# A change to a kernel

A Trainium2 kernel in Tile for eight cores. Each change is traced through the code before it is run; then its result is given, and at the end why.

## The inputs

From the reference program:

~~~python
D_MODEL = 2048
BATCH = 1
SEQ = 256
DEPTH = 1
N_MIXERS = 2
EPS = 1e-6
ML_HEADS = 8
ML_DQK = 128
ML_DV = 256
ML_CHUNK = 64
GATE_CAP = 15.0
SW_HEADS = 32
SW_KV_HEADS = 4
SW_HEAD_DIM = 64
SW_WINDOW = 128
SW_BLOCK = 128
D_FF = 5632
CONV_WIDTH = 3
kernel_name = "hybrid_mlstm_swa_convffn_adaln"
_drawn_inputs = setup_float32
def setup_float32(seed: int = 0) -> dict:
    key = jax.random.key(0)
    ks = jax.random.split(key, 24)
    D, F = D_MODEL, D_FF
    H = ML_HEADS
    ml_in = 2 * H * ML_DQK + 2 * H * ML_DV + 2 * H
    sw_in = (SW_HEADS + 2 * SW_KV_HEADS) * SW_HEAD_DIM
    def nrm(k, shape, scale):
        return jax.random.normal(k, shape, jnp.float32) * scale
    f_bias = jnp.linspace(3.0, 6.0, H, dtype=jnp.float32)
    gate_bias = jnp.concatenate([nrm(ks[4], (H,), 0.1), f_bias + nrm(ks[5], (H,), 0.1)])
    return {
        "x": nrm(ks[0], (BATCH, SEQ, D), 1.0),
        "c": nrm(ks[1], (BATCH, D), 1.0),
        "l0_w_mod": nrm(ks[2], (D, 6 * D), 0.5 * D ** -0.5),
        "l0_b_mod": nrm(ks[3], (6 * D,), 0.01),
        "l0_w_in": nrm(ks[6], (D, ml_in), D ** -0.5),
        "l0_gate_bias": gate_bias,
        "l0_h_norm": 1.0 + nrm(ks[7], (H * ML_DV,), 0.02),
        "l0_w_out": nrm(ks[8], (H * ML_DV, D), (H * ML_DV) ** -0.5),
        "l0_w_up": nrm(ks[9], (D, 2 * F), D ** -0.5),
        "l0_conv_w": nrm(ks[10], (CONV_WIDTH, 2 * F), CONV_WIDTH ** -0.5),
        "l0_conv_b": nrm(ks[11], (2 * F,), 0.01),
        "l0_w_down": nrm(ks[12], (F, D), F ** -0.5),
        "l1_w_mod": nrm(ks[13], (D, 6 * D), 0.5 * D ** -0.5),
        "l1_b_mod": nrm(ks[14], (6 * D,), 0.01),
        "l1_w_qkv": nrm(ks[15], (D, sw_in), D ** -0.5),
        "l1_q_norm": 1.0 + nrm(ks[16], (SW_HEAD_DIM,), 0.02),
        "l1_k_norm": 1.0 + nrm(ks[17], (SW_HEAD_DIM,), 0.02),
        "l1_sinks": nrm(ks[18], (SW_HEADS,), 1.0),
        "l1_w_out": nrm(ks[19], (SW_HEADS * SW_HEAD_DIM, D), (SW_HEADS * SW_HEAD_DIM) ** -0.5),
        "l1_w_up": nrm(ks[20], (D, 2 * F), D ** -0.5),
        "l1_conv_w": nrm(ks[21], (CONV_WIDTH, 2 * F), CONV_WIDTH ** -0.5),
        "l1_conv_b": nrm(ks[22], (2 * F,), 0.01),
        "l1_w_down": nrm(ks[23], (F, D), F ** -0.5),
    }
def setup_float32(seed=0):
    import zlib
    import numpy as np
    out = dict(_drawn_inputs(seed))
    spreads = {}
    factors = {'l0_b_mod': 4.938, 'l0_h_norm': 78.974, 'l0_conv_b': 87.613}
    for name, (base, spread) in spreads.items():
        noise = np.random.default_rng([zlib.crc32(name.encode()), seed]).standard_normal(out[name].shape)
        drawn = base * np.exp(spread * noise) if base else spread * noise
        out[name] = __import__('jax').numpy.asarray(drawn.astype(out[name].dtype))
    for name, factor in factors.items():
        out[name] = (out[name] * factor).astype(out[name].dtype)
    return out
def setup_inputs():
    return {k: jnp.asarray(v).astype(jnp.bfloat16) for k, v in setup_float32(0).items()}
~~~

## The kernel

This version passes the check below.

~~~python
import concourse.bass as bass
import concourse.tile as tile
from concourse import mybir
from concourse.libnrt import PhysicalAddress, get_dma_mask_from_physical, logical_to_physical_core_id
from concourse.masks import make_identity
BF = mybir.dt.bfloat16
F32 = mybir.dt.float32
ACT = mybir.ActivationFunctionType
ALU = mybir.AluOpType
D = 2048
S = 256
NH = 8
DK = 128
DV = 256
FF = 5632
FC = FF // 8
KT = D // 128
EPS = 1e-6
CAP = 15.0
GROUPS = [list(range(8))]
def input_shard_spec():
    return {}
def kernel(tc, ins, outs):
    nc = tc.nc
    with nc.allow_non_contiguous_dma(reason="per-core column slices"), nc.allow_low_precision(
        reason="bf16 operands"
    ):
        _body(tc, nc, ins, outs[0])
def _body(tc, nc, ins, out):
    x_d = ins["x"]
    w_mod = ins["l0_w_mod"]
    w_in = ins["l0_w_in"]
    w_out = ins["l0_w_out"]
    w_up = ins["l0_w_up"]
    w_down = ins["l0_w_down"]
    pe, act, dve, pool, sp = nc.tensor, nc.scalar, nc.vector, nc.gpsimd, nc.sync
    ET = mybir.EngineType
    with (
        tc.sbuf_pool(name="per", bufs=1) as per,
        tc.sbuf_pool(name="wk", bufs=2) as wk,
        tc.sbuf_pool(name="wmp", bufs=3) as wmp,
        tc.psum_pool(name="pm", bufs=5) as pm,
        tc.psum_pool(name="pt", bufs=3) as pt,
        tc.manual_schedule(engines={ET.PE, ET.Activation, ET.DVE, ET.Pool, ET.SP}),
    ):
        def P(shape, dt, name):
            return per.tile(shape, dt, name=name)
        ev0 = P([128, 8, 4], F32, "ev0")
        ev1 = [P([128, 8, 2, 128], BF, f"ev1_{h}") for h in range(2)]
        UC = [128, 129]
        NU = [2 * c + 2 for c in UC]
        ev2 = [P([128, 8, NU[h]], BF, f"ev2_{h}") for h in range(2)]
        PIECES = [(0, 0, 256), (1, 0, 192), (1, 192, 64)]
        ev3 = [P([128, 8, n], BF, f"ev3_{i}") for i, (_, _, n) in enumerate(PIECES)]
        ev4 = [P([128, 8, 256], BF, f"ev4_{t}") for t in range(2)]
        qkx = P([128, 3, S], BF, "qkx")
        shared = [ev0, qkx, *ev1, *ev2, *ev3, *ev4]
        history = []
        last = [4]
        def load(dst, src, depth=4):
            depth = last[0] = max(depth, last[0] - 1)
            i = sp.dma_start(out=dst, in_=src)
            if len(history) >= depth:
                tc.add_manual_dep(i.ins, history[-depth], mybir.DependencyInfo(
                    mybir.DependencyClass.Sync, mybir.DependencyReason.DATA), reason="bounded load queue")
            history.append(i.ins.name)
        c16 = P([16, 128], BF, "c16")
        act.dma_start(out=c16[:], in_=ins["c"][0, :].rearrange("(k p) -> k p", p=128))
        xr = per.tile([128, 2, D], BF, name="xr", tag="big8")
        def load_x(t):
            for h in range(2):
                load(xr[:, t, h * 1024:(h + 1) * 1024], x_d[0, t * 128:(t + 1) * 128, h * 1024:(h + 1) * 1024])
        load_x(0)
        load_x(1)
        pid = nc.partition_id(engines=[ET.SP, ET.Pool, ET.DVE])
        act.preload_act_table_set("natural_log_exp_and_others")
        wmod_v = w_mod.rearrange("(k p) (s n) -> p k s n", p=128, s=6)
        def load_mod(seg, step=4, depth=None):
            w = wmp.tile([128, KT, 256], BF, name=f"wm{seg}", tag="wm")
            k = 0
            while k < KT:
                n = KT - k if KT - k == 4 else step
                load(w[:, k:k + n, :], wmod_v[:, k:k + n, seg, bass.ds(pid * 256, 256)], depth or {4: 4, 2: 5}[step])
                k += n
            return w
        wsc1 = load_mod(1)
        wsh1 = load_mod(0)
        idb = P([128, 128], BF, "idb")
        make_identity(nc, idb[:])
        st = P([14, 128], BF, "st")
        pool.dma_start(out=st[0:12, :], in_=ins["l0_b_mod"].rearrange("(s n) -> s n", s=6)[:, bass.ds(pid * 256, 256)]
                       .rearrange("s (j p) -> s j p", p=128))
        pool.dma_start(out=st[12:14, :], in_=ins["l0_h_norm"][bass.ds(pid * 256, 256)].rearrange("(j p) -> j p", p=128))
        gb = P([128, 2], BF, "gb")
        pool.dma_start(out=gb[:], in_=ins["l0_gate_bias"].rearrange("(a h) -> a h", h=8)[:, bass.ds(pid, 1)]
                       .rearrange("a h -> (a h)").partition_broadcast(128))
        xs = P([128, 2, 256], BF, "xs")
        for t in range(2):
            pool.tensor_copy(xs[:, t, :], xr[:, t, bass.ds(pid * 256, 256)])
        epst = P([128, 1], F32, "epst")
        dve.memset(epst[:], EPS)
        idf = P([128, 128], F32, "idf")
        make_identity(nc, idf[:])
        maskT = P([128, 128], BF, "maskT")
        dve.memset(maskT[:], 0.0)
        pool.affine_select(out=maskT[:], in_=maskT[:], compare_op=ALU.is_ge, fill=-30000.0,
                           base=0, pattern=[[1, 128]], channel_multiplier=-1)
        tri = P([128, 128], F32, "tri")
        dve.memset(tri[:], 1.0)
        pool.affine_select(out=tri[:], in_=tri[:], compare_op=ALU.is_ge, fill=0.0,
                           base=0, pattern=[[1, 128]], channel_multiplier=-1)
        zer = P([128, 512], BF, "zer")
        dve.memset(zer[:], 0.0)
        win_v = w_in.rearrange("(k p) n -> p k n", p=128)
        win = per.tile([128, KT * 784], BF, name="win", tag="win")
        wg = win[:, 0:KT * 16].rearrange("p (k n) -> p k n", k=KT)
        wqk = win[:, KT * 16:KT * 272].rearrange("p (k n) -> p k n", k=KT)
        wv = win[:, KT * 272:KT * 528].rearrange("p (k n) -> p k n", k=KT)
        wo = win[:, KT * 528:KT * 784].rearrange("p (k n) -> p k n", k=KT)
        load(wg[:], win_v[:, :, 6144:6160])
        qk0 = (pid // 2) * 256 + (pid % 2) * 1024
        for k in range(0, KT, 2):
            load(wqk[:, k:k + 2, :], win_v[:, k:k + 2, bass.ds(qk0, 256)], 7)
        for k in range(0, KT, 4):
            load(wv[:, k:k + 4, :], win_v[:, k:k + 4, bass.ds(2048 + pid * 256, 256)])
        for k in range(0, KT, 4):
            load(wo[:, k:k + 4, :], win_v[:, k:k + 4, bass.ds(4096 + pid * 256, 256)])
        wout = P([128, KT, 256], BF, "wout")
        wout_v = w_out.rearrange("(k p) n -> p k n", p=128)
        for k, n in ((0, 3), (3, 3), (6, 3), (9, 3), (12, 4)):
            load(wout[:, k:k + n, :], wout_v[:, k:k + n, bass.ds(pid * 256, 256)], 5)
        wmg1 = load_mod(2, 2)
        wsc2 = load_mod(4, 4, 9)
        wsh2 = load_mod(3, 2)
        wu = P([128, 2, KT, 512], BF, "wu")
        wuc = P([128, 2, KT, 256], BF, "wuc")
        wup_v = w_up.rearrange("(k p) (a n) -> p k a n", p=128, a=2)
        for c in range(3):
            for a in range(2):
                n = 4 if c or a else 2
                for k in range(0, KT, n):
                    dst = wu[:, a, k:k + n, c * 256:(c + 1) * 256] if c < 2 else wuc[:, a, k:k + n, :]
                    load(dst, wup_v[:, k:k + n, a, bass.ds(pid * FC + min(c * 256, FC - 256), 256)], 4 if n == 4 else 5)
        wd = per.tile([128, 6, D], BF, name="wd", tag="win")
        wmg2 = load_mod(5)
        for k in range(6):
            lo = 64 if k == 5 else 0
            for h in range(1 if lo else 2):
                w = D if lo else D // 2
                load(wd[lo:128, k, h * w:(h + 1) * w],
                     w_down[bass.ds(pid * FC + k * 128, 128 - lo), h * w:(h + 1) * w])
        v1 = P([128, 2, 256], BF, "v1")
        aT = P([128, 6, S], BF, "aT")
        onesb = P([128, 1], BF, "onesb")
        onesf = P([128, 128], F32, "onesf")
        negf = P([1, 128], BF, "negf")
        with tc.collective(replica_groups=GROUPS, shared_outs=[b[:] for b in shared], sems=14) as cc:
            sems = list(cc.sems)
            def exchange(dst, src, pattern, rearrange=False):
                sem = sems.pop(0)
                kw = dict(rearrange=pattern) if rearrange else dict(repeat=pattern)
                cc.remote_dma_broadcast_einops(dst, src, remote_sem=sem, **kw)
                cc.wait_inc(sem, 16, acquire=[dst])
            def point_to_point(target, dst, src, engines):
                sem = sems.pop(0)
                for arm in tc.SwitchCoreId([ET.Pool], n=512):
                    rank = arm.logical % 8
                    to = logical_to_physical_core_id(arm.logical - rank + target(rank), arm.node_id_4, trn_type="TRN2")
                    mask, n = 0, 0
                    for e in range(16):
                        if n < engines and get_dma_mask_from_physical(arm.pa.phys, to) >> e & 1:
                            mask, n = mask | 1 << e, n + 1
                    assert n == engines
                    pa = PhysicalAddress.from_phys(to, node_id=arm.node_id_4)
                    cc.remote_dma(dst(rank), src(rank), remote_sem=sem, pid=pa.pnc, routing_id=pa.rid, dma_engine_mask=mask)
                return sem
            pc = pt.tile([128, 16], BF, name="pc", tag="t")
            pe.transpose(pc[:], c16[:], idb[0:16, 0:16])
            ce = wk.tile([128, 16], F32, name="ce")
            act.activation(ce[:], pc[:], ACT.Exp, scale=-1.0)
            dve.tensor_scalar(ce[:], ce[:], 1.0, None, ALU.add)
            dve.reciprocal(ce[:], ce[:])
            sc = P([128, 16], BF, "sc")
            scf = P([128, 16], F32, "scf")
            dve.tensor_tensor(scf[:], ce[:], pc[:], ALU.mult)
            dve.tensor_copy(sc[:], scf[:])
            dve.memset(onesf[:], 1.0)
            dve.memset(onesb[:], 1.0)
            dve.memset(negf[:], -1.0)
            dve.memset(aT[0:64, 5, :], 0.0)
            xnT = P([128, KT, S], BF, "xnT")
            def warm(n):
                pw = pt.tile([128, 512], F32, name="pw", tag="t")
                for _ in range(n):
                    pe.matmul(pw[:], idb[:], zer[:], start=True, stop=True)
            def gemv_start(w):
                ps = [pt.tile([128, 1], F32, name="pg", tag="t") for _ in range(2)]
                for g in range(4):
                    gemv_part(ps, w, g)
                return ps
            def gemv_part(ps, w, g):
                for j in range(2):
                    for k in range(4 * g, 4 * g + 4):
                        pe.matmul(ps[j][:], w[:, k, j * 128:(j + 1) * 128], sc[:, k:k + 1], start=k == 0, stop=k == KT - 1)
            def gemv_end(ps, dst, seg):
                for j in range(2):
                    b = cols[:, seg * 2 + j:seg * 2 + j + 1]
                    if j:
                        act.activation(dst[:, j:j + 1], ps[j][:], ACT.Identity, bias=b)
                    else:
                        dve.tensor_scalar(dst[:, j:j + 1], ps[j][:], b, None, ALU.add)
            def gemv(w, dst, seg):
                gemv_end(gemv_start(w), dst, seg)
            def squares(t):
                ss = wk.tile([128, 2], F32, name="ss")
                for h in range(2):
                    junk = xnT[:, 12:16, :].rearrange("p k t -> p (k t)")
                    act.activation(junk, xr[:, t, h * 1024:(h + 1) * 1024], ACT.Square, accum_out=ss[:, h:h + 1])
                return ss
            def root(ss):
                s1 = wk.tile([128, 1], F32, name="s1")
                dve.tensor_tensor(s1[:], ss[:, 0:1], ss[:, 1:2], ALU.add)
                act.activation(s1[:], s1[:], ACT.Ln, scale=1.0 / D, bias=epst[:])
                act.activation(s1[:], s1[:], ACT.Exp, scale=-0.5)
                return s1
            def normalise(t, h, s1):
                dve.tensor_scalar(xr[:, t, h * 512:(h + 1) * 512], xr[:, t, h * 512:(h + 1) * 512], s1[:], None, ALU.mult)
            def trans(t, k):
                px = pt.tile([128, 4, 128], BF, name="px", tag="t")
                for i in range(4):
                    pe.transpose(px[:, i, :], xr[:, t, (k + i) * 128:(k + i + 1) * 128], idb[:])
                return px
            def evac_x(t, g, px, eng=dve):
                dst = xnT[:, 4 * g:4 * g + 4, t * 128:(t + 1) * 128]
                if eng is act:
                    act.activation(dst, px[:], ACT.Copy)
                else:
                    dve.tensor_copy(dst, px[:])
            cols = P([128, 14], F32, "cols")
            pst = pt.tile([128, 14], BF, name="pst", tag="t")
            warm(6)
            pe.transpose(pst[:], st[:], idb[0:14, 0:14])
            s1 = root(squares(0))
            dve.tensor_copy(cols[:], pst[:])
            dve.tensor_scalar(cols[:, 2:4], cols[:, 2:4], 1.0, None, ALU.add)
            dve.tensor_scalar(cols[:, 8:10], cols[:, 8:10], 1.0, None, ALU.add)
            ss1 = squares(1)
            for g in range(4):
                normalise(0, g, s1)
            pxs0 = []
            for g in range(4):
                pxs0.append(trans(0, 4 * g))
                if g == 2:
                    s1 = root(ss1)
                if g > 0:
                    evac_x(0, g - 1, pxs0[g - 1])
            for g in range(4):
                normalise(1, g, s1)
                if g == 0:
                    evac_x(0, 3, pxs0[3])
            mine0 = P([128, 4], F32, "mine0")
            pg0 = gemv_start(wsc1)
            pg1 = [pm.tile([128, 1], F32, name="pg", tag="m") for _ in range(2)]
            for g in range(4):
                evac_x(1, g, trans(1, 4 * g), act if g in (1, 3) else dve)
                if g == 0:
                    gemv_end(pg0, mine0[:, 2:4], 1)
                if g < 3:
                    gemv_part(pg1, wsh1, g)
            gemv_part(pg1, wsh1, 3)
            gemv_end(pg1, mine0[:, 0:2], 0)
            warm(6)
            exchange(ev0[:], mine0[:], "R p f -> S p R f")
            ccol = P([44, 128], BF, "ccol")
            pool.memset(ccol[:], 0.0)
            for j in range(4):
                src = (ins["l0_conv_w"][j] if j < 3 else ins["l0_conv_b"]).rearrange("(a f) -> a f", a=2)
                r0 = j * 11
                pool.dma_start(out=ccol[r0:r0 + 10, :], in_=src[:, bass.ds(pid * FC, 640)].rearrange("a (t p) -> a t p", p=128))
                pool.dma_start(out=ccol[r0 + 10:r0 + 11, :], in_=src[:, bass.ds(pid * FC + 640, 64)])
            hmT = xnT
            def modulate(eng, dst, src, k):
                r, j = k // 2, k % 2
                if eng is act:
                    act.activation(dst, src, ACT.Identity, scale=ev0[:, r, 2 + j:3 + j], bias=ev0[:, r, j:j + 1])
                else:
                    eng.tensor_scalar(dst, src, ev0[:, r, 2 + j:3 + j], ev0[:, r, j:j + 1], ALU.mult, ALU.add)
            pgt = [pt.tile([128, 16], F32, name=f"pgt{t}", tag="t") for t in range(2)]
            pq = [pm.tile([128, S], F32, name=f"pq{a}", tag="m") for a in range(2)]
            for k in range(KT):
                modulate(act if k % 3 == 2 else dve, hmT[:, k, :], xnT[:, k, :], k)
                for t in range(2):
                    pe.matmul(pgt[t][:], hmT[:, k, t * 128:(t + 1) * 128], wg[:, k, :], start=k == 0, stop=k == KT - 1)
                for a in range(2):
                    pe.matmul(pq[a][:], wqk[:, k, a * 128:(a + 1) * 128], hmT[:, k, :], start=k == 0, stop=k == KT - 1)
            gq = P([128, 2, 2], F32, "gq")
            for t in range(2):
                dve.tensor_tensor(gq[:, t, :], pgt[t][:].rearrange("p (a h) -> p a h", a=2)[:, :, bass.ds(pid, 1)]
                                  .rearrange("p a h -> p (a h)"), gb[:], ALU.add)
            act.activation(qkx[:, 0, :], pq[0][:], ACT.Copy, scale=DK ** -0.25)
            dve.tensor_scalar(qkx[:, 2, :], pq[1][:], DK ** -0.25, None, ALU.mult)
            swap = point_to_point(lambda rank: rank ^ 1, lambda rank: qkx[:, 1, :], lambda rank: qkx[:, 2 - 2 * (rank & 1), :], 16)
            cc.wait_inc(swap, 16, acquire=[qkx[:, 1, :]])
            pv = [pm.tile([128, 256], F32, name=f"pv{t}", tag="m") for t in range(2)]
            def v_proj(u0, u1):
                for k in range(2 * u0, 2 * u1):
                    for t in range(2):
                        pe.matmul(pv[t][:], hmT[:, k, t * 128:(t + 1) * 128], wv[:, k, :], start=k == 0, stop=k == KT - 1)
            v_proj(0, 4)
            gf = gq[:].rearrange("p t c -> p (t c)")
            ge = P([128, 4], F32, "ge")
            act.activation(ge[:], gf, ACT.Exp, scale=-2.0 / CAP)
            dve.tensor_scalar(ge[:], ge[:], 1.0, None, ALU.add)
            dve.reciprocal(ge[:], ge[:])
            gc = P([128, 2, 2], F32, "gc")
            dve.tensor_scalar(gc[:].rearrange("p t c -> p (t c)"), ge[:], 2 * CAP, -CAP, ALU.mult, ALU.add)
            ef = P([128, 2], F32, "ef")
            act.activation(ef[:], gc[:, :, 1], ACT.Exp, scale=-1.0)
            nlf = P([128, 2], F32, "nlf")
            act.activation(nlf[:], ef[:], ACT.Ln, bias=1.0)
            pcs = pt.tile([128, 2], F32, name="pcs", tag="t")
            pe.matmul(pcs[:, 0:1], tri[:], nlf[:, 0:1], start=True, stop=True)
            pe.matmul(pcs[:, 1:2], tri[:], nlf[:, 1:2], start=True, stop=False)
            pe.matmul(pcs[:, 1:2], onesf[:], nlf[:, 0:1], start=False, stop=True)
            acol = P([128, 2], F32, "acol")
            dve.tensor_tensor(acol[:], pcs[:], gc[:, :, 0], ALU.add)
            nF = P([128, 2], F32, "nF")
            dve.tensor_copy(nF[:], pcs[:])
            v_proj(4, 6)
            qT = P([128, S], BF, "qT")
            kT = P([128, S], BF, "kT")
            dve.tensor_copy(qT[:], qkx[:, bass.ds(pid % 2, 1), :].rearrange("p a t -> p (a t)"))
            dve.tensor_copy(kT[:], qkx[:, bass.ds(pid % 2 + 1, 1), :].rearrange("p a t -> p (a t)"))
            psc = pm.tile([128, 3, 128], F32, name="psc", tag="m")
            TS = ((0, 0), (1, 0), (1, 1))
            par = pt.tile([1, 256], F32, name="par", tag="t")
            for t in range(2):
                pe.transpose(par[:, t * 128:(t + 1) * 128], acol[:, t:t + 1], idf[:])
            mrow = P([1, 256], BF, "mrow")
            dve.tensor_tensor_scan(out=mrow[:], data0=zer[0:1, 0:256], data1=par[:], initial=0.0, op0=ALU.max, op1=ALU.max)
            v_proj(6, 7)
            for i, (t, s) in enumerate(TS):
                pe.matmul(psc[:, i, :], kT[:, s * 128:(s + 1) * 128], qT[:, t * 128:(t + 1) * 128], start=True, stop=True)
            v_proj(7, 8)
            for t in range(2):
                act.activation(v1[:, t, :], pv[t][:], ACT.Copy)
            dms = {}
            for t, s in TS:
                pdm = pt.tile([128, 128], F32, name="pdm", tag="t")
                if s == t:
                    pe.matmul(pdm[:], idb[:], maskT[:], start=True, stop=False)
                pe.matmul(pdm[:], negf[:], mrow[:, t * 128:(t + 1) * 128], start=s != t, stop=True)
                dm = P([128, 128], F32, f"dm{t}{s}")
                act.activation(dm[:], pdm[:], ACT.Exp, bias=acol[:, s:s + 1])
                dms[t, s] = dm
            po = [pm.tile([128, 2, 128], F32, name="po", tag="m")]
            def o_proj(t, u0, u1):
                for u in range(u0, u1):
                    j, k = u // KT, u % KT
                    pe.matmul(po[t][:, j, :], wo[:, k, j * 128:(j + 1) * 128], hmT[:, k, t * 128:(t + 1) * 128],
                              start=k == 0, stop=k == KT - 1)
            o_proj(0, 0, 8)
            pcl = pt.tile([128, 2, 2], BF, name="pcl", tag="t")
            for t in range(2):
                pe.transpose(pcl[:, t, 0:1], mrow[:, t * 128:(t + 1) * 128], idb[0:1, 0:1])
            ptl = {}
            for i, (t, s) in enumerate(TS):
                w = P([128, 128], BF, f"ptl{t}{s}")
                dve.tensor_tensor(w[:], dms[t, s][:], psc[:, i, :], ALU.mult)
                ptl[t, s] = w
            em = P([128, 2], F32, "em")
            dve.tensor_tensor(em[:], nF[:], pcl[:, :, 0], ALU.subtract)
            act.activation(em[:], em[:], ACT.Exp)
            o_proj(0, 8, 16)
            pn = [pm.tile([128, 256], F32, name=f"pn{t}", tag="m") for t in range(2)]
            pden = pt.tile([128, 2], F32, name="pden", tag="t")
            ssq = P([128, 2], F32, "ssq")
            for t in range(2):
                for s in range(t + 1):
                    pe.matmul(pden[:, t:t + 1], ptl[t, s][:], onesb[:], start=s == 0, stop=s == t)
            for t in range(2):
                for s in range(t + 1):
                    pe.matmul(pn[t][:], ptl[t, s][:], v1[:, s, :], start=s == 0, stop=s == t)
            o_proj(0, 16, 32)
            rd = P([128, 2], F32, "rd")
            dve.scalar_tensor_tensor(rd[:], pden[:], -1.0, em[:], ALU.mult, ALU.max)
            dve.tensor_tensor(rd[:], rd[:], pden[:], ALU.max)
            dve.scalar_tensor_tensor(rd[:], rd[:], EPS, rd[:], ALU.mult, ALU.mult)
            msq = P([128, 2], F32, "msq")
            def head_norm(t):
                jk = wk.tile([128, 256], BF, name="jk")
                act.activation(jk[:], pn[t][:], ACT.Square, accum_out=ssq[:, t:t + 1])
                act.activation(msq[:, t:t + 1], ssq[:, t:t + 1], ACT.Ln, scale=1.0 / DV, bias=rd[:, t:t + 1])
                act.activation(msq[:, t:t + 1], msq[:, t:t + 1], ACT.Exp, scale=-0.5)
                og = wk.tile([128, 256], BF, name="og")
                dve.tensor_scalar(og[:], pn[t][:], msq[:, t:t + 1], None, ALU.mult)
                return og
            def turn(og):
                pog = pt.tile([128, 2, 128], BF, name="pog", tag="t")
                for j in range(2):
                    pe.transpose(pog[:, j, :], og[:, j * 128:(j + 1) * 128], idb[:])
                w = wk.tile([128, 2, 128], BF, name="ogT")
                for j in range(2):
                    dve.tensor_scalar(w[:, j, :], pog[:, j, :], cols[:, 12 + j:13 + j], None, ALU.mult)
                return w
            def gate(t):
                eo = wk.tile([128, 2, 128], F32, name="eo")
                act.activation(eo[:], po[t][:], ACT.Exp, scale=-1.0)
                act.activation(eo[:], eo[:], ACT.Ln, bias=1.0)
                sg = wk.tile([128, 2, 128], BF, name="sgo")
                act.activation(sg[:], eo[:], ACT.Exp, scale=-1.0)
                return sg
            def send_o(t, ogT, sg):
                o1 = P([128, 2, 128], BF, f"o1_{t}")
                dve.tensor_tensor(o1[:], ogT[:], sg[:], ALU.mult)
                exchange(ev1[t][:], o1[:], "R p j f -> S p R j f")
            xsT = P([128, 2, S], BF, "xsT")
            pxs = pt.tile([128, 2, S], BF, name="pxs", tag="t")
            for j in range(2):
                for t in range(2):
                    pe.transpose(pxs[:, j, t * 128:(t + 1) * 128], xs[:, t, j * 128:(j + 1) * 128], idb[:])
            po.append(pm.tile([128, 2, 128], F32, name="po", tag="m"))
            og0 = head_norm(0)
            sg0 = gate(0)
            o_proj(1, 0, 6)
            ogT0 = turn(og0)
            send_o(0, ogT0, sg0)
            og1 = head_norm(1)
            dve.tensor_copy(xsT[:], pxs[:])
            o_proj(1, 6, 14)
            g1 = P([128, 2], F32, "g1")
            sc2 = P([128, 2], F32, "sc2")
            gemv(wmg1, g1[:], 2)
            ogT1 = turn(og1)
            o_proj(1, 14, 32)
            sg1 = gate(1)
            gemv(wsc2, sc2[:], 4)
            send_o(1, ogT1, sg1)
            ccols = P([128, 44], F32, "ccols")
            pcc = pt.tile([128, 44], BF, name="pcc", tag="t")
            pe.transpose(pcc[:], ccol[:], idb[0:44, 0:44])
            dve.tensor_copy(ccols[:], pcc[:])
            wsum = P([128, 11], F32, "wsum")
            dve.tensor_tensor(wsum[:], ccols[:, 0:11], ccols[:, 11:22], ALU.add)
            dve.tensor_tensor(wsum[:], wsum[:], ccols[:, 22:33], ALU.add)
            warm(2)
            def cw(tap, ft):
                return ccols[:, tap * 11 + ft:tap * 11 + ft + 1]
            x1T = [P([128, 2, 128], F32, f"x1T{t}") for t in range(2)]
            hf = [P([128, NU[t]], BF, f"hf{t}") for t in range(2)]
            x1 = [P([128, 256], F32, f"x1_{t}") for t in range(2)]
            py = []
            def w_out_proj(t, j):
                if j == 0:
                    py.append(pm.tile([128, 2, 128], F32, name="py", tag="m"))
                for k in range(KT):
                    pe.matmul(py[t][:, j, :], wout[:, k, j * 128:(j + 1) * 128], ev1[t][:, k // 2, k % 2, :],
                              start=k == 0, stop=k == KT - 1)
            def residual_sum(t):
                u = UC[t]
                sq = wk.tile([128, 2, 128], BF, name="sq")
                prs = pt.tile([128, 1], F32, name="prs", tag="t")
                for j in range(2):
                    dve.scalar_tensor_tensor(x1T[t][:, j, :], py[t][:, j, :], g1[:, j:j + 1],
                                             xsT[:, j, t * 128:(t + 1) * 128], ALU.mult, ALU.add)
                    act.activation(sq[:, j, :], x1T[t][:, j, :], ACT.Square)
                sqs[t] = (sq, prs)
            sqs = {}
            def scale_hf(t):
                u = UC[t]
                dve.tensor_scalar(hf[t][:, 0:128], x1T[t][:, 0, :], sc2[:, 0:1], None, ALU.mult)
                act.activation(hf[t][:, u:u + 128], x1T[t][:, 1, :], ACT.Copy, scale=sc2[:, 1:2])
            def send_hf(t):
                u = UC[t]
                sq, prs = sqs[t]
                for j in range(2):
                    pe.matmul(prs[:], sq[:, j, :], onesb[:], start=j == 0, stop=j == 1)
                dve.tensor_copy(hf[t][:, 2 * u:2 * u + 1], prs[:])
                dve.tensor_tensor(hf[t][:, 2 * u + 1:2 * u + 2], prs[:], hf[t][:, 2 * u:2 * u + 1], ALU.subtract)
                exchange(ev2[t][:], hf[t][:], "R p f -> S p R f")
            def residual(t):
                pxx = pt.tile([128, 256], F32, name="pxx", tag="t")
                for j in range(2):
                    pe.transpose(pxx[:, j * 128:(j + 1) * 128], x1T[t][:, j, :], idf[:])
                act.activation(x1[t][:], pxx[:], ACT.Copy)
            rb = [P([128, 128], F32, f"rb{t}") for t in range(2)]
            def rstd(t):
                u = UC[t]
                tot = wk.tile([128, 1], F32, name="tot")
                dve.reduce_sum(tot[:], ev2[t][:, :, 2 * u:2 * u + 2], axis=mybir.AxisListType.XY)
                if t == 0:
                    act.activation(tot[:], tot[:], ACT.Ln, scale=1.0 / D, bias=epst[:])
                    act.activation(tot[:], tot[:], ACT.Exp, scale=-0.5)
                    y = tot
                else:
                    I32 = mybir.dt.int32
                    v = wk.tile([128, 1], F32, name="nv")
                    dve.tensor_scalar(v[:], tot[:], 1.0 / D, EPS, ALU.mult, ALU.add)
                    y = wk.tile([128, 1], F32, name="ny")
                    sh = wk.tile([128, 1], I32, name="nsh")
                    dve.tensor_scalar(sh[:], v[:].bitcast(I32), 1, None, ALU.logical_shift_right)
                    dve.tensor_scalar(y[:].bitcast(I32), sh[:], -1, 0x5F3759DF, ALU.mult, ALU.add)
                    w = wk.tile([128, 1], F32, name="nw")
                    for _ in range(2):
                        dve.tensor_tensor(w[:], y[:], y[:], ALU.mult)
                        dve.tensor_scalar(w[:], w[:], v[:], -0.5, ALU.mult, ALU.mult)
                        dve.scalar_tensor_tensor(y[:], w[:], 1.5, y[:], ALU.add, ALU.mult)
                dg = wk.tile([128, 128], F32, name="dg")
                dve.tensor_scalar(dg[:], idf[:], y[:], None, ALU.mult)
                return dg
            def spread(t, dg):
                prb = pt.tile([128, 128], F32, name="prb", tag="t")
                pe.matmul(prb[:], onesf[:], dg[:], start=True, stop=True)
                act.activation(rb[t][:], prb[:], ACT.Copy)
            w_out_proj(0, 0)
            w_out_proj(0, 1)
            residual_sum(0)
            warm(3)
            scale_hf(0)
            send_hf(0)
            gemv(wsh2, hf[1][:, 0:258].rearrange("p (j n) -> p j n", j=2)[:, :, 128], 3)
            residual(0)
            w_out_proj(1, 0)
            w_out_proj(1, 1)
            residual_sum(1)
            scale_hf(1)
            wux = P([128, KT, 2, 64], BF, "wux")
            zz = [P([128, 2 + S], BF, f"zz{ft}") for ft in range(11)]
            bs = P([128, 11], F32, "bs")
            pus = {}
            gates = {}
            acs = {}
            pool.memset(wd[0:64, 5, :], 0.0)
            def mm_up(t, ft, k):
                u = UC[t]
                if ft < 10:
                    a, i = ft // 5, ft % 5
                    w = wu[:, a, k, i * 128:(i + 1) * 128] if i < 4 else wuc[:, a, k, 64:192]
                else:
                    w = wux[:, k].rearrange("p a n -> p (a n)")
                pe.matmul(pus[t, ft][:], w, ev2[t][:, k // 2, (k % 2) * u:(k % 2) * u + u], start=k == 0, stop=k == KT - 1)
            def new_up(t, ft):
                pus[t, ft] = pm.tile([128, UC[t]], F32, name="pu", tag="m")
            def evac(t, ft):
                pu, z = pus[t, ft], zz[ft]
                dve.tensor_tensor(z[:, 2 + t * 128:130 + t * 128], pu[:, 0:128], rb[t][:], ALU.mult)
                if t == 1:
                    ac = wk.tile([128, S], F32, name="ac", bufs=4)
                    acs[ft] = ac
                    sh = pu[:, 128:129]
                    act.activation(bs[:, ft:ft + 1], sh, ACT.Identity, scale=wsum[:, ft:ft + 1], bias=cw(3, ft))
                    act.activation(z[:, 0:2], sh.to_broadcast([128, 2]), ACT.Copy, scale=-1.0)
                    act.activation(ac[:], z[:, 2:258], ACT.Identity, scale=cw(2, ft), bias=bs[:, ft:ft + 1])
            def tap(ft, i):
                z, ac = zz[ft], acs[ft]
                dve.scalar_tensor_tensor(ac[:], z[:, i:i + S], cw(i, ft), ac[:], ALU.mult, ALU.add)
            def gate_of(ft):
                r = slice(64, 128) if ft == 10 else slice(0, 128)
                sg = P([128, S], BF, f"sg{ft}")
                act.activation(sg[r, :], acs[ft][0:r.stop - r.start, :], ACT.Silu)
                gates[ft] = sg
            def product(ft):
                ac = acs[ft]
                if ft < 10:
                    dve.tensor_tensor(aT[:, ft - 5, :], gates[ft - 5][:], ac[:], ALU.mult)
                else:
                    dve.tensor_tensor(aT[64:128, 5, :], gates[10][64:128, :], ac[64:128, :], ALU.mult)
            convs = []
            products = []
            def finish_conv(between=lambda: None):
                ft = convs.pop(0) if convs else None
                if ft is not None:
                    tap(ft, 1)
                between()
                if ft is not None:
                    tap(ft, 0)
                    if ft < 5 or ft == 10:
                        gate_of(ft)
                while products:
                    product(products.pop(0))
                if ft is not None and ft >= 5:
                    products.append(ft)
            g2 = P([128, 2], F32, "g2")
            g2p = P([128, 2, 2], BF, "g2p")
            g2b = P([128, 256], F32, "g2b")
            def g2_gemv():
                gemv(wmg2, g2, 5)
                dve.tensor_copy(g2p[:, 0, :], g2[:])
                dve.tensor_tensor(g2p[:, 1, :], g2[:], g2p[:, 0, :], ALU.subtract)
            def g2_spread():
                pgb = pt.tile([128, 256], F32, name="pgb", tag="t")
                for j in range(2):
                    for i in range(2):
                        pe.matmul(pgb[:, j * 128:(j + 1) * 128], g2p[:, i, j:j + 1].to_broadcast([128, 128]), idb[:],
                                  start=i == 0, stop=i == 1)
                dve.tensor_copy(g2b[:], pgb[:])
            def extra(eng, a, k0, k1):
                for k in range(k0, k1, 4):
                    eng.tensor_copy(wux[:, k:k + 4, a], wuc[:, a, k:k + 4, 192:256])
            def group(t, fts, hooks={}):
                for ft in fts:
                    new_up(t, ft)
                for k in range(KT):
                    for ft in fts:
                        mm_up(t, ft, k)
                    if k in hooks:
                        hooks[k]()
                if t or rb_ready:
                    for ft in fts:
                        evac(t, ft)
            def second_half(fts):
                for ft in fts:
                    new_up(1, ft)
                    for k in range(KT):
                        mm_up(1, ft, k)
                    if dgs:
                        if ft == fts[0]:
                            continue
                        spread(1, dgs.pop())
                        evac(1, fts[0])
                        convs.append(fts[0])
                    finish_conv(lambda: evac(1, ft))
                    convs.append(ft)
            dgs = []
            rb_ready = []
            def hook1():
                send_hf(1)
                dgs.append(rstd(0))
            group(0, [0, 1], {1: hook1})
            spread(0, dgs.pop())
            act.preload_act_table_set("silu_and_others")
            rb_ready.append(0)
            evac(0, 0)
            evac(0, 1)
            dgs.append(rstd(1))
            residual(1)
            second_half([0, 1])
            group(0, [5, 6])
            second_half([5, 6])
            for fts in ([2, 3], [7, 8]):
                group(0, fts)
                second_half(fts)
            group(0, [4])
            extra(dve, 0, 0, 16)
            second_half([4])
            group(0, [9])
            extra(dve, 1, 0, 16)
            second_half([9])
            group(0, [10])
            second_half([10])
            finish_conv()
            finish_conv()
            part_ = per.tile([128, 2 * D], BF, name="part", tag="big8")
            part, o = [], 0
            for _, _, n in PIECES:
                part.append(part_[:, o:o + 8 * n].rearrange("p (s c) -> p s c", s=8))
                o += 8 * n
            KD = [0, 1, 2, 3, 4, 5]
            def down_bank(t, b, ks, pd):
                for k in ks:
                    rhs = wd[:, k, :].rearrange("p (s c) -> p s c", s=8)[:, :, b * 64:(b + 1) * 64]
                    pe.matmul(pd[:].rearrange("p (s c) -> p s c", s=8), aT[:, k, t * 128:(t + 1) * 128], rhs,
                              start=k == KD[0], stop=k == KD[-1])
            def down_out(t, b, pd, eng):
                i = 0 if t == 0 else 1 + b // 3
                dst = part[i][:, :, b * 64 - PIECES[i][1]:b * 64 - PIECES[i][1] + 64]
                src = pd[:].rearrange("p (s c) -> p s c", s=8)
                if eng is act:
                    act.activation(dst, src, ACT.Copy)
                else:
                    dve.tensor_copy(dst, src)
            def send_part(i):
                exchange(ev3[i][:], part[i], "R p S f -> S p R f", rearrange=True)
            def final_sum(i):
                n = PIECES[i][2]
                if i == 0:
                    f = wk.tile([128, n], F32, name="f0", bufs=1)
                    dve.reduce_sum(f[:], ev3[0][:].rearrange("p r f -> p f r"), axis=mybir.AxisListType.X)
                else:
                    f = pt.tile([128, n], F32, name="pf", tag="t")
                    for r in range(8):
                        pe.matmul(f[:], idb[:], ev3[i][:, r, :], start=r == 0, stop=r == 7)
                return f
            def final_part(i):
                t, c, n = PIECES[i]
                f = final_sum(i)
                f1 = wk.tile([128, 256], F32, name="f1")
                dve.tensor_tensor(f1[:, 0:n], f[:], g2b[:, c:c + n], ALU.mult)
                fin = P([128, n], BF, f"fin{i}")
                dve.tensor_tensor(fin[:], f1[:, 0:n], x1[t][:, c:c + n], ALU.add)
                return fin
            def final(i, fin):
                t, c, n = PIECES[i]
                exchange(ev4[t][:, :, c:c + n], fin[:], "R p f -> S p R f")
                if c + n == 256:
                    with tc.If(pid == 0):
                        sp.dma_start(out=out[0, t * 128:(t + 1) * 128, :], in_=ev4[t][:].rearrange("p r f -> p (r f)"))
            banks = [pm.tile([128, 512], F32, name="pd", tag="m") for _ in range(4)]
            for k in KD:
                if k == KD[-1]:
                    g2_gemv()
                for b in range(4):
                    down_bank(0, b, [k], banks[b])
            for b in range(4):
                down_out(0, b, banks[b], act if b % 2 else dve)
            send_part(0)
            for b in range(4):
                pd = pm.tile([128, 512], F32, name="pd", tag="m")
                down_bank(1, b, KD, pd)
                if b < 3:
                    down_out(1, b, pd, act)
                    if b == 0:
                        g2_spread()
                    if b == 1:
                        f0 = final_part(0)
                    if b == 2:
                        send_part(1)
                else:
                    down_out(1, b, pd, act)
                    send_part(2)
            final(0, f0)
            final(1, final_part(1))
            final(2, final_part(2))
~~~

## The check

Each version is built for the chip and then run in the instruction-level simulator with its race detector on. The run must end, and the outputs must be finite and agree with the reference within bounds. A version can fail by a data race, a semaphore race, a deadlock, NaN or inf, wrong values, a read of memory that it has not written, or a refusal by the build. The simulator fills memory that was never written with NaN and refuses most reads of bytes that still belong to an earlier tile. Tile gives a tile its slot at its first write; tiles of one tag take their slots in the order in which the code first writes them, while other ready work may be reordered; a deadlock over slots is found when the kernel is built.

## Change 1, to the kernel above

~~~diff
--- before.py
+++ after.py
@@ -130,7 +130,7 @@
         for k, n in ((0, 3), (3, 3), (6, 3), (9, 3), (12, 4)):
             load(wout[:, k:k + n, :], wout_v[:, k:k + n, bass.ds(pid * 256, 256)], 5)
         wmg1 = load_mod(2, 2)
-        wsc2 = load_mod(4, 4, 9)
+        wsc2 = load_mod(4, 2)
         wsh2 = load_mod(3, 2)
         wu = P([128, 2, KT, 512], BF, "wu")
         wuc = P([128, 2, KT, 256], BF, "wuc")
@@ -261,15 +261,15 @@
             mine0 = P([128, 4], F32, "mine0")
             pg0 = gemv_start(wsc1)
             pg1 = [pm.tile([128, 1], F32, name="pg", tag="m") for _ in range(2)]
-            for g in range(4):
-                evac_x(1, g, trans(1, 4 * g), act if g in (1, 3) else dve)
+            for g in range(3):
+                evac_x(1, g, trans(1, 4 * g), act if g == 1 else dve)
                 if g == 0:
                     gemv_end(pg0, mine0[:, 2:4], 1)
-                if g < 3:
-                    gemv_part(pg1, wsh1, g)
+                gemv_part(pg1, wsh1, g)
             gemv_part(pg1, wsh1, 3)
             gemv_end(pg1, mine0[:, 0:2], 0)
-            warm(6)
+            evac_x(1, 3, trans(1, 12))
+            warm(5)
             exchange(ev0[:], mine0[:], "R p f -> S p R f")
             ccol = P([44, 128], BF, "ccol")
             pool.memset(ccol[:], 0.0)
@@ -452,16 +452,16 @@
             py = []
             def w_out_proj(t, j):
                 if j == 0:
-                    py.append(pm.tile([128, 2, 128], F32, name="py", tag="m"))
+                    py.append([pm.tile([128, 128], F32, name="py", tag="m") for _ in range(2)])
                 for k in range(KT):
-                    pe.matmul(py[t][:, j, :], wout[:, k, j * 128:(j + 1) * 128], ev1[t][:, k // 2, k % 2, :],
+                    pe.matmul(py[t][j][:], wout[:, k, j * 128:(j + 1) * 128], ev1[t][:, k // 2, k % 2, :],
                               start=k == 0, stop=k == KT - 1)
             def residual_sum(t):
                 u = UC[t]
                 sq = wk.tile([128, 2, 128], BF, name="sq")
                 prs = pt.tile([128, 1], F32, name="prs", tag="t")
                 for j in range(2):
-                    dve.scalar_tensor_tensor(x1T[t][:, j, :], py[t][:, j, :], g1[:, j:j + 1],
+                    dve.scalar_tensor_tensor(x1T[t][:, j, :], py[t][j][:], g1[:, j:j + 1],
                                              xsT[:, j, t * 128:(t + 1) * 128], ALU.mult, ALU.add)
                     act.activation(sq[:, j, :], x1T[t][:, j, :], ACT.Square)
                 sqs[t] = (sq, prs)
@@ -613,12 +613,6 @@
                     new_up(1, ft)
                     for k in range(KT):
                         mm_up(1, ft, k)
-                    if dgs:
-                        if ft == fts[0]:
-                            continue
-                        spread(1, dgs.pop())
-                        evac(1, fts[0])
-                        convs.append(fts[0])
                     finish_conv(lambda: evac(1, ft))
                     convs.append(ft)
             dgs = []
@@ -634,8 +628,14 @@
             evac(0, 1)
             dgs.append(rstd(1))
             residual(1)
-            second_half([0, 1])
-            group(0, [5, 6])
+            for ft in (0, 1):
+                new_up(1, ft)
+                for k in range(KT):
+                    mm_up(1, ft, k)
+            group(0, [5, 6], {3: lambda: spread(1, dgs.pop())})
+            for ft in (0, 1):
+                evac(1, ft)
+                convs.append(ft)
             second_half([5, 6])
             for fts in ([2, 3], [7, 8]):
                 group(0, fts)
@@ -643,11 +643,10 @@
             group(0, [4])
             extra(dve, 0, 0, 16)
             second_half([4])
-            group(0, [9])
             extra(dve, 1, 0, 16)
-            second_half([9])
-            group(0, [10])
-            second_half([10])
+            for ft in (10, 9):
+                group(0, [ft])
+                second_half([ft])
             finish_conv()
             finish_conv()
             part_ = per.tile([128, 2 * D], BF, name="part", tag="big8")
@@ -655,7 +654,7 @@
             for _, _, n in PIECES:
                 part.append(part_[:, o:o + 8 * n].rearrange("p (s c) -> p s c", s=8))
                 o += 8 * n
-            KD = [0, 1, 2, 3, 4, 5]
+            KD = [0, 1, 2, 3, 5, 4]
             def down_bank(t, b, ks, pd):
                 for k in ks:
                     rhs = wd[:, k, :].rearrange("p (s c) -> p s c", s=8)[:, :, b * 64:(b + 1) * 64]
@@ -697,7 +696,7 @@
                         sp.dma_start(out=out[0, t * 128:(t + 1) * 128, :], in_=ev4[t][:].rearrange("p r f -> p (r f)"))
             banks = [pm.tile([128, 512], F32, name="pd", tag="m") for _ in range(4)]
             for k in KD:
-                if k == KD[-1]:
+                if k == KD[-2]:
                     g2_gemv()
                 for b in range(4):
                     down_bank(0, b, [k], banks[b])
~~~

### Trace

1. The diff, hunk by hunk.
- `wsc2 = load_mod(4, 2)`: eight SP loads of two k rows, depth 5, in place of four at depth 9. Tag `wm`, three slots.
- The t=1 transpose loop: group 3 leaves the loop and runs after `gemv_end(pg1, ...)`, evacuated by DVE. `warm(5)` replaces `warm(6)`. Tag `t` of `pt`, buffer `xnT[:, 12:16, 128:256]`.
- `py`: two `[128,128]` F32 tiles per t in place of one `[128,2,128]`. Tag `m`, five banks.
- `second_half`: the `dgs` branch is removed.
- The first second half is written out: the matmuls of (1,0) and (1,1), then `group(0, [5, 6])` with `spread(1, ...)` at k=3, then both evacs and both `convs.append`.
- The order of the last tiles becomes 10 then 9, with `extra(dve, 1, 0, 16)` ahead of both.
- `KD = [0, 1, 2, 3, 5, 4]`, and the `g2_gemv` hook moves to `KD[-2]`.

2. `wsc2` load. Tiles of tag `wm` in order are wsc1, wsh1, wmg1, wsc2, wsh2, wmg2, so wsc2 takes the slot of wsc1, whose last reader is `gemv_start(wsc1)`. Trips run k=0, 2, ..., 14. At k=12, `KT - k == 4` makes n=4, so the trips are 0,2,4,6,8,10 with n=2 and 12 with n=4: seven loads, not the eight of step 1, and they cover all 16 rows. Each dependency points to an earlier DMA on the same list, so no backward wait arises.

3. Moved transpose. Does `trans(1, 12)` find a `t` slot, and is its input ready? Of the three slots, pg0 holds two until `gemv_end(pg0, ...)` after the g=0 evac, and the first px takes the third. From g=1 on, earlier px tiles are evacuated one by one, so a slot frees up with no reader behind it in program order. Its input `xr[:, 1, 1536:2048]` was scaled by `normalise(1, 3, s1)` earlier. `pg1` lives in `pm`, so interleaved accumulation stays in separate banks. `hmT[:, 12:16]` is first read in the `modulate` loop, after the moved evac. One warm matmul fewer touches only `pw`. This closes.

4. Two `py` tiles. Tag `m` order before them is po0, pn0, pn1, po1. Their last readers are `gate(0)`, `head_norm(0)`, `head_norm(1)` and `gate(1)`, all written before `w_out_proj(0, 0)`. The two py0 banks are released by `residual_sum(0)`, the two py1 banks by `residual_sum(1)`, ahead of `group(0, [0, 1])`. At most four are held at once. Each accumulation now has its own bank, and `py[t][j][:]` in `residual_sum` has the shape `[128,128]` that its other operands have.

5. PSUM in the written-out second half. Live `m` tiles: pus(0,0) and pus(0,1) go at `evac(0, 0)` and `evac(0, 1)`. Then (1,0), (1,1), (0,5), (0,6) hold four. `rb_ready` is non-empty, so `group` evacuates (0,5) and (0,6) at its end with `rb[0]`; then (1,0) and (1,1) follow with `rb[1]`. Could `evac(1, 0)` wait on something behind it? `rb[1]` comes from `spread` at k=3, whose `dg` came from `rstd(1)` before; PE reaches that matmul without any slot that evac must free. The fifth bank serves (1,5). No cycle.

6. The `convs` queue. In the old form, ft=1 appended 0, popped it inside `finish_conv`, then appended 1: the queue left with length 1. Now both 0 and 1 are appended with nothing popped: length 2. Each trip of `second_half` pops one and appends one, so the length stays 2.

7. Does the `ac` ring of four hold? Run by hand:
- ft=5 pops 0, convs [1,5]. ft=6 pops 1, convs [5,6].
- ft=2 pops 5, products [5], convs [6,2]. ft=3 pops 6: live ac are 5,6,2,3, then `product(5)`; products [6], convs [2,3].
- ft=7 pops 2: live 6,2,3,7, then `product(6)`. ft=8 pops 3, convs [7,8].
- ft=4 pops 7, products [7], convs [8,4]. ft=10 pops 8: live 7,8,4,10, then `product(7)`; products [8], convs [4,10].
- ft=9 pops 4: live 8,4,10,9, then `gate_of(4)` and `product(8)`; products empty, convs [10,9].
Never more than four, and each gate precedes its product.

8. Are two closing `finish_conv()` calls enough for a queue of two? The first pops 10: `tap(10, 1)`, `tap(10, 0)`, `gate_of(10)`; the `while products` loop finds nothing; `products.append(10)`. The second pops 9: both taps, no gate, then `product(10)`, and last `products.append(9)`. The append stands after the drain loop, so products ends as [9], and the next line is `part_ = per.tile(...)`. In the old form the length was one: the first call popped 10 and ran `product(9)`, the second had `ft = None` and ran `product(10)`.

9. Who writes `aT[:, 4, :]` then? `product(ft)` writes `aT[:, ft - 5, :]`, so only `product(9)` writes index 4. Other writers: `dve.memset(aT[0:64, 5, :], 0.0)` and `product(10)` on `aT[64:128, 5, :]`. `product(5)` to `product(8)` give indices 0 to 3. Index 4 has no writer at all.

10. Who reads it? `down_bank(0, b, [k], ...)` with k=4, now the last of `KD`, uses `aT[:, 4, 0:128]` as the stationary operand; t=1 reads `aT[:, 4, 128:256]`. `aT` is a bufs=1 tile of its own name, so no earlier tile leaves valid data under that name. The bytes hold the simulator's NaN fill.

11. Remaining places. `extra(dve, 0, ...)` and `extra(dve, 1, ...)` both precede `group(0, [10])`, so `wux` is whole. With KD reordered, `start` is at k=0 and `stop` at k=4, both consistent; `wd[0:64, 5, :]` is zeroed early by Pool. `g2_gemv` one step earlier takes two `pt` slots, and `g2_spread` reads `g2p` later.

12. Weighing: slot use, ring depth and ordering hold up, but one product is never issued on any schedule. The forecast is a read of the never-written `aT[:, 4, :]` by the first-half down projection.

Verdict before the run: it reads memory that it has not written, or goes out of bounds (chance of passing: 3 in 100).

### Result

The version read memory that it had not written, or went out of bounds.

~~~text
concourse.bass_interp.WorkerFailure: Worker process crashed during simulation: 1 (exit code 1), 2 (exit code 1), 3 (exit code 1), 4 (exit code 1), 5 (exit code 1), 6 (exit code 1), 7 (exit code 1), 8 (exit code 1)
Worker 1 raised RuntimeError: Attempt to read data for sbuf tensor aT_271 (id: 40) accessed memory that's uninitialized
(The other workers' errors are in this exception's `raised`, and on stderr.)
~~~

## Trying a fix

Steps 8 to 10 name the fault: the message's uninitialized `aT_271` (id: 40), raised by worker 1, is tile `aT`, whose index 4 only `product(9)` writes. The repair must drain the leftover `[9]`; a third `finish_conv()` does this and keeps the new order.

~~~diff
--- before.py
+++ after.py
@@ -650,4 +650,5 @@
             finish_conv()
             finish_conv()
+            finish_conv()
             part_ = per.tile([128, 2 * D], BF, name="part", tag="big8")
             part, o = [], 0
~~~

The third call finds `convs` empty, issues no tap and runs `product(9)`. By then `gates[4]` exists and both taps of 9 are done, so `aT[:, 4, :]` is written before k=4 reads it. No tile or semaphore is added, and the `ac` ring already holds 9. What could remain is a fault behind the first one, in the moved transpose, the split `py` or the late `spread`; their slot orders close by hand. Chance of passing: 92 in 100.

The patched version passed the check.

The run confirms that `product(9)` was the missing writer and that no other fault stops the check; the patched version was not run on a chip. The third closing call cures the fault, adds no order beyond the lost product, and gives up nothing of the change. The queue stays at two. By the code, a `finish_conv()` after the two written-out appends would restore length one.

## Why change 1 failed

The deciding rule is that no plain matmul may read bytes never written; it comes from the check. In the code, `finish_conv` drains `products` before it appends, so the last tile popped needs one more call. Before the change the queue held one tile, which left the second closing call free for the last product. On a chip the down projection would multiply leftover SBUF bytes, so the output would be wrong too.

The trace in hindsight. The forecast was right. Step 8 decided it by running the two closing calls on a queue of two; steps 9 and 10 tied the lost product to its unwritten slice.

Step 1 is false in "eight SP loads of two k rows": the trips are six loads of two rows and one of four, seven in all. Step 2 reaches that count, but its own "Trips run k=0, 2, ..., 14" is false for the same reason: no trip starts at k=14. The queue contents and the peak of four live `ac` tiles in step 7 recount correctly.

The message confirms the unwritten buffer, not which read met it. The pass of the patched version, which keeps the separate `py` banks, the moved transpose, the seven-load `wsc2` and the new `KD`, settles the doubts about those in the simulator only.

To carry over. When a software pipeline's prologue is rewritten so that items are appended without a matching pop, recount the queue length through to the drain, and check that the fixed number of closing calls still issues the last item's delayed stage.
